# A change to a kernel

A Trainium2 kernel in raw Bass. Each change is traced through the code before it is run; then its result is given, and at the end why.

## The inputs

From the reference program:

~~~python
D_MODEL = 1024
BATCH = 1
SEQ = 256
DEPTH = 2
HEAD_DIM = 64
Q_BLOCK = 128
A_HEADS = 4
A_QK = A_HEADS * 2 * HEAD_DIM
A_V = A_HEADS * 2 * HEAD_DIM
B_HEADS = 8
B_W = B_HEADS * HEAD_DIM
GRID_W = 64
NA_ROWS_MAX = 8
NA_COLS = 16
C_HEADS = 8
C_W = C_HEADS * HEAD_DIM
C_CONFIGS = ((128, 1), (512, 4), (2048, 16))
T5_BUCKETS = 32
T5_MAX_DIST = 1024
T5_HEADS = A_HEADS + C_HEADS
D_FF = 2816
N_BRANCH = 3
IN_SPLITS = [A_QK, A_QK, A_V, B_W, B_W, B_W, C_W, C_W, C_W]
IN_COLS = sum(IN_SPLITS) + N_BRANCH * D_MODEL
EPS = 1e-6
kernel_name = "hybrid_gated_diff_na_dilated_encoder"
_drawn_inputs = setup_inputs
def setup_inputs(seed: int = 0) -> dict:
    key = jax.random.key(seed)
    ks = jax.random.split(key, 26)
    nrm = lambda k, shape, s: jax.random.normal(k, shape, jnp.float32) * s
    gain = lambda k, shape: 1.0 + 0.05 * jax.random.normal(k, shape, jnp.float32)
    D = D_MODEL
    return {
        "x": nrm(ks[0], (BATCH, SEQ, D), 1.0),
        "g_ff1": gain(ks[1], (DEPTH, D)),
        "w1_ff1": nrm(ks[2], (DEPTH, D, D_FF), D ** -0.5),
        "w3_ff1": nrm(ks[3], (DEPTH, D, D_FF), D ** -0.5),
        "w2_ff1": nrm(ks[4], (DEPTH, D_FF, D), D_FF ** -0.5),
        "g_mix": gain(ks[5], (DEPTH, D)),
        "w_in": nrm(ks[6], (DEPTH, D, IN_COLS), D ** -0.5),
        "lam_q1": nrm(ks[7], (DEPTH, HEAD_DIM), 0.1),
        "lam_k1": nrm(ks[8], (DEPTH, HEAD_DIM), 0.1),
        "lam_q2": nrm(ks[9], (DEPTH, HEAD_DIM), 0.1),
        "lam_k2": nrm(ks[10], (DEPTH, HEAD_DIM), 0.1),
        "subln_g": gain(ks[11], (DEPTH, 2 * HEAD_DIM)),
        "na_rpb": nrm(ks[12], (DEPTH, B_HEADS, 2 * NA_ROWS_MAX - 1, 2 * NA_COLS - 1), 0.5),
        "t5_table": nrm(ks[13], (T5_BUCKETS, T5_HEADS), 0.5),
        "w_br_a": nrm(ks[14], (DEPTH, A_V, D), A_V ** -0.5),
        "w_br_b": nrm(ks[15], (DEPTH, B_W, D), B_W ** -0.5),
        "w_br_c": nrm(ks[16], (DEPTH, C_W, D), C_W ** -0.5),
        "w_o": nrm(ks[17], (DEPTH, D, D), D ** -0.5),
        "g_ff2": gain(ks[18], (DEPTH, D)),
        "w1_ff2": nrm(ks[19], (DEPTH, D, D_FF), D ** -0.5),
        "w3_ff2": nrm(ks[20], (DEPTH, D, D_FF), D ** -0.5),
        "w2_ff2": nrm(ks[21], (DEPTH, D_FF, D), D_FF ** -0.5),
        "g_final": gain(ks[22], (D,)),
    }
def setup_inputs(seed=0):
    import zlib
    import numpy as np
    out = dict(_drawn_inputs(seed))
    spreads = {}
    factors = {'lam_q2': 5.341}
    for name, (base, spread) in spreads.items():
        noise = np.random.default_rng([zlib.crc32(name.encode()), seed]).standard_normal(out[name].shape)
        drawn = base * np.exp(spread * noise) if base else spread * noise
        out[name] = __import__('jax').numpy.asarray(drawn.astype(out[name].dtype))
    for name, factor in factors.items():
        out[name] = (out[name] * factor).astype(out[name].dtype)
    return out
~~~

## The kernel

This version passes the check below. Parts that the changes do not touch are left out, as marked.

~~~python
from contextlib import ExitStack
import math
import concourse.bass as bass
from concourse import mybir
F32 = mybir.dt.float32
F32R = mybir.dt.float32r
ALU = mybir.AluOpType
ACT = mybir.ActivationFunctionType
P = 128
D = 1024
S = 256
DEPTH = 2
DFF = 2816
TILES = S // P
KC = D // P
FC = 256
CHUNKS = DFF // FC
DH = 64
HEADS_W = 512
BLK = HEADS_W // P
A_HEADS, B_HEADS, C_HEADS = 4, 8, 8
GRID_W, NA_COLS, NA_ROWS = 64, 16, 8
EPS = 1e-6
BIG = 1e30
BC, BB, BA = 0, 1, 2
UCOLS = 2048
SLOTS = 3
# ... lines 28 to 41 left out
PAIRS = 12
OT_AT = {4: [(BC, 0)], 6: [(BC, 1)], 9: [(BB, 0)], 10: [(BB, 1)], 14: [(BA, 0), (BA, 1)]}
G_FF1, G_MIX, G_FF2, G_NEXT, SUBLN, NEGLAM, NPAR = 0, 8, 16, 24, 32, 33, 34
T5_HEADS = A_HEADS + C_HEADS
GRID_H = S // GRID_W
assert (UNITS - U_WO - 1) % SLOTS == 0 and U_MIX % SLOTS == 0
RPB_ROWS, RPB_PITCH = TILES * GRID_H, 128
MASK_AT = [6 + 3 * j for j in range(DEPTH * BLK + 1)]
# ... lines 50 to 62 left out
def map_columns(ap, other=False):
    return bass.AP(ap.tensor, ap.offset + (DH if other else 0), [list(ap.ap[0]), [S - DH if other else S + DH, 2], [P, TILES], [1, DH]])
def bcast(ap, n):
    return bass.AP(ap.tensor, ap.offset, [list(ap.ap[0]), list(ap.ap[-1]), [0, n]])
def build(nc, x_in, stream, params_in, lam_in, g_final, t5_table, rpb, c_ident, c_mask, c_onehot, c_lncount, out):
    with ExitStack() as ctx:
        def sb(name, shape, dt=F32):
            return ctx.enter_context(nc.sbuf_tensor(name, shape, dt))
# ... lines 71 to 73 left out
        whi = sb("whi", [P, SLOTS, UCOLS], F32R)
        wlo = sb("wlo", [P, SLOTS, UCOLS], F32R)
        x = sb("x", [P, TILES, D])
        xT = sb("xT", [P, KC, 2, S], F32R)
        xTh, xTl = xT[:, :, 0, :], xT[:, :, 1, :]
        nat = sb("nat", [P, 4, 512])
        silu = sb("silu", [P, TILES, FC])
        pTa = silu
        h = sb("h", [P, TILES, FC])
        h_flat, silu_flat = (part[:, :, :].rearrange("p a b -> p (a b)") for part in (h, silu))
        rms_row, rms_diag = h[:, 0, :], h[:, 1, :]
        ones = silu[:, 0, 0:P]
        hTh = sb("hTh", [P, 2, S], F32R)
        hTl = sb("hTl", [P, 2, S], F32R)
        vh, vl = hTh, hTl
        hTh_last = sb("hTh_last", [P, 2, S], F32R)
        hTl_last = sb("hTl_last", [P, 2, S], F32R)
        qkT = sb("qkT", [P, 3, 2, BLK, S])
        pairh, pairl = hTh_last, hTl_last
        merged = qkT[:, BC, :, :, :].rearrange("p a b s -> p a (b s)")
        v = sb("v", [P, 3, TILES, HEADS_W])
        gate = sb("gate", [P, 2, TILES, D])
        bias = sb("bias", [P, 2, 2, TILES, S])
        sneg = sb("sneg", [P, 2, TILES, S])
        probs = sb("probs", [P, 2, TILES, S])
        pTh = sb("pTh", [P, 2, TILES, S], F32R)
        pTl = sb("pTl", [P, 2, TILES, S], F32R)
        o = sb("o", [P, TILES, HEADS_W])
        ff_row, ff_diag, ff_ones = o[:, 0, 0:S], o[:, 0, S:2 * S], o[:, 1, 0:P]
        oTh = sb("oTh", [P, BLK, S], F32R)
        oTl = sb("oTl", [P, BLK, S], F32R)
# ... lines 105 to 111 stand in the diff
        sumsq = sb("sumsq", [P, TILES])
        meansq = sb("meansq", [P, TILES])
        rstd = sb("rstd", [P, 3, TILES])
        negmax = sb("negmax", [P, 2, TILES])
        den = sb("den", [P, 2, TILES])
        warm_in = sneg[:, 0, 0, :].bitcast(mybir.dt.bfloat16)
# ... lines 118 to 130 left out
        bank = [ctx.enter_context(nc.psum_tensor(f"bank{i}", [P, 512], F32)) for i in range(8)]
        t5_rows = nc.dram_tensor("t5_rows", [T5_HEADS, 512], F32, kind="Internal").ap()
        masked = nc.dram_tensor("masked", [DEPTH * BLK, P, 2 * TILES * S], F32, kind="Internal").ap()
# ... lines 134 to 137 left out
        tail_done, tail_x, tail_square, tail_mean, tail_rstd, x_times_g, out0_ready, out1_early, out1_late = map(
            sem, ("tail_done", "tail_x", "tail_square", "tail_mean", "tail_rstd", "x_times_g", "out0_ready", "out1_early", "out1_late"))
        ident_landed, params_landed, const_landed, mask_landed, lam_landed, t5_stored, gfin_landed, out_stored = map(
            sem, ("ident_landed", "params_landed", "const_landed", "mask_landed", "lam_landed", "t5_stored", "gfin_landed", "out_stored"))
        bias_landed = [sem(f"bias_landed{i}") for i in range(2)]
        masked_stored = sem("masked_stored")
        half_done, unit_used, quarter_turned, h_turned, scores_ready, probs_turned, pv_done, o_turned, t5_product, y_done, row_product = map(
            sem, ("half_done", "unit_used", "quarter_turned", "h_turned", "scores_ready", "probs_turned",
# ... lines 146 to 155 left out
        ff_diag_ready, ff_row_product, ff_row_ready, ff_ones_set, half_copied, summed, a_scaled = map(
            sem, ("ff_diag_ready", "ff_row_product", "ff_row_ready", "ff_ones_set", "half_copied", "summed", "a_scaled"))
# ... lines 158 to 177 left out
        def n_summed(l, f, c, blk):
            return c * BLK + ((2 * l + f) * (CHUNKS - 1) * BLK - BLK + blk + 1)
# ... lines 180 to 185 left out
        def n_bias(l, s):
            per = {BC: 2, BB: 1, BA: 1}
            return 16 * DEPTH * BLK + l * (16 * sum(per[q // 4] for q in range(s % 2, PAIRS, 2))) + 16 * sum(per[q // 4] for q in range(s % 2, s + 1, 2))
# ... lines 189 to 195 left out
        def product_banks(j):
            first = 2 if j > PAIRS + 2 and j % 2 else 0
# ... lines 198 to 200 left out
        def _(sp):
# ... lines 202 to 206 left out
            def load_unmasked(j):
                l, blk, ring = j // BLK, j % BLK, j % 2
# ... lines 209 to 219 left out
            def load_bias(l, s):
                b, blk, ring = s // 4, s % 4, s % 2
                if b == BB:
                    sp.dma_start(bias[:, ring, :, :, :].rearrange("p m t k -> p (m t k)"), masked[l * BLK + blk, :, :]).then_inc(bias_landed[ring], 16)
# ... lines 224 to 228 left out
            def load_piece(u, k):
                cols = slice(k * 512, (k + 1) * 512)
                landed = raw_landed[slot_of(u)] if k == 3 else piece_landed[3 * u + k]
                sp.dma_start(raw[:, slot_of(u), cols], stream[u, :, cols]).then_inc(landed, 16)
# ... lines 233 to 245 left out
            for l in range(DEPTH):
                for u in range(3 if l == 0 else 1, U_MIX - 2):
                    load(l, u)
                    if l == 0 and u in MASK_AT:
# ... lines 250 to 252 left out
                        if j < DEPTH * BLK:
                            load_unmasked(j)
                sp.wait_ge(t5_stored, 16)
                sp.wait_ge(masked_stored, 16 * DEPTH * BLK)
# ... lines 257 to 269 left out
            sp.dma_start(out[0, P:S, 512:D], nat[:, 3, :]).then_inc(out_stored, 16)
            sp.wait_ge(out_stored, 48)
        @block.gpsimd
        def _(pool):
# ... lines 274 to 279 left out
            def inverse_rms(l, j):
                pool.wait_ge(meansq_ready, n_norm(l, j))
                pool.tensor_tensor(rstd[:, 0, :], meansq[:, :], minus_half[:, 0:TILES], ALU.pow).then_inc(pool_pow, 1)
                pool.wait_ge(pool_pow, n_norm(l, j))
                one = rstd[:, 0, :]
                both = bass.AP(one.tensor, one.offset, [list(one.ap[0]), [0, 2], [1, TILES]])
                pool.tensor_tensor(rstd[:, 1:3, :], both, factors[:, :, :], ALU.mult).then_inc(rstd_ready, 1)
# ... lines 287 to 292 left out
            pool.tensor_tensor(products, pairs[:, :, 0, :], pairs[:, :, 1, :], ALU.mult).then_inc(lam_step, 1)
            width, step = DH, 1
            while width > 1:
                width //= 2
                pool.wait_ge(lam_step, step)
                dst = products[:, :, 0:width] if width > 1 else lam_dot[:, :].rearrange("p (a d) -> p a d", d=1)
                pool.tensor_tensor(dst, products[:, :, 0:width], products[:, :, width:2 * width], ALU.add).then_inc(lam_step, 1)
# ... lines 300 to 303 left out
            for l in range(DEPTH):
                pool.wait_ge(lam_step, step)
                neglam = params[:, l, NEGLAM:NEGLAM + 1]
# ... lines 307 to 309 left out
                pool.tensor_scalar(neglam, neglam, -lam_init(l), None, ALU.add).then_inc(setup_done, 1)
                subln = params[:, l, SUBLN:SUBLN + 1]
                pool.tensor_scalar(subln, subln, 1.0 - lam_init(l), None, ALU.mult).then_inc(setup_done, 1)
            for l in range(DEPTH):
                if l:
                    inverse_rms(l, 0)
                if l == 0:
                    pool.wait_ge(mask_landed, 16)
                    for j in range(DEPTH * BLK):
                        pool.wait_ge(bias_landed[j % 2], 32 * (j // 2 + 1))
                        tiles = bias[:, j % 2, :, :, :].rearrange("p m t k -> p (m t) k")
                        every = bass.AP(mask[:, :].tensor, mask[:, :].offset, [list(mask[:, :].ap[0]), [0, 2 * TILES], [1, S]])
                        pool.tensor_tensor(tiles, tiles, every, ALU.add).then_inc(bias_masked, 1)
# ... lines 323 to 326 left out
                pool.wait_ge(a_mean, l + 1)
                pool.tensor_tensor(a_rstd[:, :], a_meansq[:, :], minus_half[:, :], ALU.pow).then_inc(a_rstd_ready, 1)
                inverse_rms(l, 2)
                pool.memset(ff_ones, 1.0).then_inc(ff_ones_set, 1)
            for t in range(TILES):
                pool.wait_ge(tail_mean, t + 1)
# ... lines 333 to 340 stand in the diff
                if l * UNITS + u >= DEPTH * UNITS:
                    return
                s = slot_of(u)
                act.wait_ge(unit_used, n_unit(l, before_in_slot(u), i) + CREDIT)
                act.wait_ge(raw_landed[s], n_landed(l, u, i))
                act.activation(whi[:, s, :], raw[:, s, :], ACT.Copy).then_inc(hi_ready, 1)
            def piece_to_hi(u, k):
                s, cols = slot_of(u), slice(k * 512, (k + 1) * 512)
                act.wait_ge(raw_landed[s] if k == 3 else piece_landed[3 * u + k], 16)
                act.activation(whi[:, s, cols], raw[:, s, cols], ACT.Copy).then_inc(hi_ready if k == 3 else piece_hi, 1)
            def quarter(l, inst, q):
                t, n = q % 2, q // 2
                dst = xTh[:, 4 * n:4 * n + 4, t * P:(t + 1) * P]
# ... lines 354 to 359 left out
                act.activation(dst, src.rearrange("p (a b) -> p a b", a=4), ACT.Copy).then_inc(quarter_hi, 1)
            def squares(l, inst):
                for t in range(TILES):
# ... lines 363 to 366 left out
                    act.activation((probs, sneg)[t][:, :, :, :].rearrange("p a b c -> p (a b c)"), x[:, t, :], ACT.Square,
                                   accum_out=sumsq[:, t:t + 1]).then_inc(squared, 1)
# ... lines 369 to 371 left out
            def h_to_hi(l, f, c, down_done=None):
# ... lines 373 to 375 left out
                act.activation((hTh_last if down_done is None else hTh)[:, :, :], h[:, :, :], ACT.Copy).then_inc(h_hi, 1)
            def first_silu(l, f, u):
                for t in range(TILES):
                    if t == 0:
                        act.wait_ge(half_done, n_unit(l, u))
                    else:
                        act.wait_ge(unit_used, n_unit(l, u) + CREDIT)
                    act.activation(silu[:, t, :], bank[t][:, 0:FC], ACT.Silu, scale=rstd[:, 0, t:t + 1]).then_inc(silu_done, 1)
            def copy_halves(l, f, c, u, i):
                for blk in range(BLK):
                    if blk == 0:
                        act.wait_ge(half_done, n_unit(l, u, i))
                    if blk == 2:
                        act.wait_ge(unit_used, n_unit(l, u, i) + CREDIT)
                        act.wait_ge(h_split, n_chunk(l, f, c - 1))
                    part = slice(blk % 2 * S, (blk % 2 + 1) * S)
                    act.activation((h_flat if blk >= 2 else silu_flat)[:, part], bank[4 + blk][:, S:2 * S], ACT.Copy).then_inc(half_copied, 1)
# ... lines 393 to 401 left out
            def later_quarters(l, inst, u):
# ... lines 403 to 412 left out
                else:
# ... lines 414 to 416 left out
                    to_hi(l, u)
            def ffn(l, f, u0, j, following):
                to_hi(l, u0 + 3)
                act.wait_ge(rstd_ready, n_norm(l, j))
                act.activation(warm[:, :], factors[:, 0, :], ACT.Silu)
                first_silu(l, f, u0 + 1)
                to_hi(l, u0 + 4)
                def chunk(c, u, i, first=False, last=False):
                    if first:
                        first_h_to_hi(l, f)
                    else:
                        h_to_hi(l, f, c - 1, down_done=n_unit(l, u - 1, i))
# ... lines 429 to 437 stand in the diff
                    chunk(i + 2, u0 + 5, i)
                chunk(CHUNKS - 1, u0 + 3 * CHUNKS - 4, 0, last=True)
                if l < DEPTH - 1 or following != NEXT:
                    quarter(l, following, 0)
                    quarter(l, following, 1)
            def pair_to_hi(l, s):
# ... lines 444 to 453 left out
            for l in range(DEPTH):
# ... lines 455 to 458 left out
                def branch(b):
                    for p in range(3):
                        u = U_QKV + 2 * p
                        to_hi(l, u + 3, b * 2)
                        if p == 0:
                            for t in range(TILES):
                                if t == 0:
                                    act.wait_ge(half_done, n_unit(l, u + 1, b * 2))
                                else:
                                    act.wait_ge(unit_used, n_unit(l, u + 1, b * 2) + CREDIT)
                                act.activation(v[:, b, t, :], bank[t][:, :], ACT.Copy, scale=rstd[:, 0, t:t + 1]).then_inc(v_out, 1)
                        to_hi(l, u + 4, b * 2)
# ... lines 471 to 477 left out
                for j in range(len(MIX) + 4):
                    u = U_MIX + j
                    kind, b, n, a = MIX[j] if j < len(MIX) else ("wo", 0, 0, 0)
                    if kind == "gate" and a == 1:
                        for t in range(TILES):
                            if t == 0:
                                act.wait_ge(half_done, n_unit(l, u))
                            else:
                                act.wait_ge(unit_used, n_unit(l, u) + CREDIT)
                            act.activation(gate[:, b % 2, t, n * 512:(n + 1) * 512], bank[t][:, :], ACT.Tanh,
                                           scale=rstd[:, 1, t:t + 1]).then_inc(gate_ready, 1)
# ... lines 489 to 493 left out
                    for w in due[:1]:
                        to_hi(l, w)
# ... lines 496 to 504 left out
                    if j < PAIRS:
                        if j >= 1:
                            act.wait_ge(probs_turned, n_probs_turned(l, j - 1, 0 if j - 1 >= 8 else 1))
                        for m in range(2):
                            act.wait_ge(biased, l * 24 + 2 * j + m + 1)
                            for t in range(TILES):
                                e = act.activation(probs[:, m, t, ::-1], sneg[:, m, t, :], ACT.Exp, scale=-1.0,
                                                   bias=negmax[:, m, t:t + 1], accum_out=den[:, m, t:t + 1])
                            e.then_inc(exp_done, 1)
                    for b2, half in OT_AT.get(j, []):
# ... lines 515 to 519 left out
                            act.wait_ge(unit_used, n_unit(l, U_MIX + 9) + CREDIT)
                        dst, src = o_parts(b2, half)[0], o_turns(b2, half)
                        act.activation(dst, src, ACT.Copy, **({"scale": params[:, l, SUBLN:SUBLN + 1]} if b2 == BA else {})).then_inc(o_hi, 1)
                    for w in due[1:]:
                        to_hi(l, w)
                later_quarters(l, 3, U_FFN2 + 2)
# ... lines 526 to 535 stand in the diff
            act.wait_ge(x_times_g, 3)
            act.wait_ge(tail_rstd, 2)
            act.activation(nat[:, 2, :], gate[:, 1, 1, 0:512], ACT.Copy, scale=tail_scale[:, 1:2]).then_inc(out1_early, 1)
            act.wait_ge(out1_early, 1)
            act.dma_start(out[0, P:S, 0:512], nat[:, 2, :]).then_inc(out_stored, 16)
        @block.tensor
        def _(pe):
            def three(dst, sh, sl, mh, ml, start, stop):
                pe.matmul(dst, sh, mh, start=start, stop=False)
                pe.matmul(dst, sh, ml, start=False, stop=False)
                return pe.matmul(dst, sl, mh, start=False, stop=stop)
            def opening_unit(u, k0, dst, start, stop, order, turn_at=None, turn=None):
                s, q0 = slot_of(u), k0 // 2
                split_waited, piece_waited = set(), set()
                for at, (k, t) in enumerate(order):
                    if at == turn_at:
                        turn()
                    cols, w = slice(t * P, (t + 1) * P), slice(k * 512, (k + 1) * 512)
                    sh, sl, mh, ml = xTh[:, k0 + k, cols], xTl[:, k0 + k, cols], whi[:, s, w], wlo[:, s, w]
                    if t not in split_waited:
                        pe.wait_ge(quarter_hi, n_quarter(0, 0, q0 + t))
                    if k not in piece_waited:
                        if k < 3:
                            pe.wait_ge(piece_hi, 3 * u + k + 1)
# ... lines 560 to 574 stand in the diff
                        last.then_inc(half_done if t == 0 else unit_used, 1)
            def unit_rows(l, u, i, th, tl, k0, dst, start, stop, before=(None, None), mid=None, pieces=False):
                s = slot_of(u)
                if not pieces:
                    pe.wait_ge(unit_split, n_unit(l, u, i) + CREDIT)
                for t in range(TILES):
# ... lines 581 to 584 left out
                    for k in range(4):
# ... lines 586 to 590 left out
                        cols, w = slice(t * P, (t + 1) * P), slice(k * 512, (k + 1) * 512)
                        last = three(dst[t], th[:, k0 + k, cols], tl[:, k0 + k, cols], whi[:, s, w], wlo[:, s, w],
                                     start and k == 0, stop and k == 3)
                    last.then_inc(half_done if t == 0 else unit_used, 1)
# ... lines 595 to 614 left out
                    turn_quarter(l, inst, 3)
                return go
            def ffn(l, f, u0, inst, following):
                ab = [bank[0][:, :], bank[1][:, :]]
                opening = l == f == 0
                def up_columns(c, u, i, a, first=False):
# ... lines 621 to 645 stand in the diff
                    for t in range(TILES):
                        for j in range(2):
                            last = pe.transpose(bank[2][:, j * S + t * P:j * S + (t + 1) * P], h[:, t, j * P:(j + 1) * P], ident[:, :])
                    last.then_inc(h_turned, 1)
                def row_of_rstd():
                    pe.wait_ge(ff_ones_set, l + f + 1)
                    pe.wait_ge(ff_diag_ready, 2 * l + f + 1)
                    for t in range(TILES):
                        w = slice(t * P, (t + 1) * P)
                        last = pe.matmul(bank[3][:, w], ff_ones, ff_diag[:, w], start=True, stop=True)
                    last.then_inc(ff_row_product, 1)
                def down_to_tail(c, u):
                    s = slot_of(u)
                    pe.wait_ge(unit_split, n_unit(l, u) + CREDIT)
# ... lines 660 to 670 stand in the diff
                    th, tl = (hTh_last, hTl_last) if last_chunk else (hTh, hTl)
                    pe.wait_ge(unit_split, n_unit(l, u, i) + CREDIT)
                    pe.wait_ge(h_split, n_chunk(l, f, c))
                    for n in range(2):
                        for t in range(TILES):
                            for j in range(2):
                                cols, w = slice(t * P, (t + 1) * P), slice(j * D + n * 512, j * D + (n + 1) * 512)
                                last = three(bank[2 * n + t][:, :], th[:, j, cols], tl[:, j, cols], whi[:, s, w], wlo[:, s, w],
                                             start and j == 0, stop and j == 1)
                                if last_chunk and (n, t, j) == (1, 0, 0):
                                    turn_quarter(l, following, 1)
                            if last_chunk and t == 0:
                                last.then_inc(y_done, 1)
                        last.then_inc(half_done if n == 0 else unit_used, 1)
# ... lines 685 to 691 stand in the diff
                    unit_rows(l, u0, 0, xTh, xTl, 0, ab, True, False, before=(split(l, inst, 0), split(l, inst, 1)), mid=later_quarters(l, inst))
                    unit_rows(l, u0 + 1, 0, xTh, xTl, 4, ab, False, True, before=(split(l, inst, 2), split(l, inst, 3)))
                up_columns(1, u0 + 2, 0, 0, first=True)
                turn_first_h()
                row_of_rstd()
                if opening:
                    pe.wait_ge(const_landed, 48)
                    pe.matmul(bank[1][0:T5_HEADS, :], t5_sb[:, :], v[0:32, 0, 0, :], start=True, stop=True).then_inc(t5_product, 1)
                up_columns(1, u0 + 3, 0, 1, first=True)
# ... lines 701 to 703 left out
                down(0, u0 + 4, 0, True, False)
# ... lines 705 to 708 left out
                with pe.Fori(0, CHUNKS - 3) as i:
                    chunk(i + 2, u0 + 5, i)
                chunk(CHUNKS - 1, u0 + 3 * CHUNKS - 4, 0)
                if l == DEPTH - 1 and f == 1:
                    down_to_tail(CHUNKS - 1, u0 + 3 * CHUNKS - 1)
                else:
                    down(CHUNKS - 1, u0 + 3 * CHUNKS - 1, 0, False, True)
# ... lines 716 to 722 left out
            for l in range(DEPTH):
                ffn(l, 0, U_FFN1, 0, 1)
                u = U_QKV
                def unit_columns(u, i, k0, p, start, stop):
                    s = slot_of(u)
                    pe.wait_ge(unit_split, n_unit(l, u, i) + CREDIT)
                    for blk in range(BLK):
                        dst = bank[2 * p + blk // 2][:, blk % 2 * S:(blk % 2 + 1) * S]
                        for k in range(4):
                            w = slice(k * 512 + blk * P, k * 512 + (blk + 1) * P)
                            last = three(dst, whi[:, s, w], wlo[:, s, w], xTh[:, k0 + k, :], xTl[:, k0 + k, :],
                                         start and k == 0 and blk % 2 == 0, stop and k == 3 and blk % 2 == 1)
                        if blk == 1:
                            last.then_inc(half_done, 1)
                    last.then_inc(unit_used, 1)
                def branch(b, first=False):
                    dst = [bank[0][:, :], bank[1][:, :]]
                    if first:
                        unit_rows(l, u, 0, xTh, xTl, 0, dst, True, False, before=(split(l, 1, 0), split(l, 1, 1)), mid=later_quarters(l, 1))
                        unit_rows(l, u + 1, 0, xTh, xTl, 4, dst, False, True, before=(split(l, 1, 2), split(l, 1, 3)))
                        pe.wait_ge(ones_set, l + 1)
                        pe.wait_ge(diag_ready, l + 1)
                        for t in range(TILES):
                            w = slice(t * P, (t + 1) * P)
                            last = pe.matmul(bank[6][:, w], ones, rms_diag[:, w], start=True, stop=True)
                        last.then_inc(row_product, 1)
                    else:
                        pe.wait_ge(v_out, l * 6 + b * 2)
                        unit_rows(l, u, b * 2, xTh, xTl, 0, dst, True, False)
                        unit_rows(l, u + 1, b * 2, xTh, xTl, 4, dst, False, True)
                    for p in (1, 2):
                        if not first:
# ... lines 755 to 757 left out
                branch(0, first=True)
                for b in (1, 2):
                    branch(b)
                def scores(s):
# ... lines 762 to 765 left out
                    for t in range(TILES):
                        for m in range(2):
                            if s and t == 0:
                                pe.wait_ge(biased, l * 24 + 2 * (s - 1) + m + 1)
                            rows = slice(DH * m, DH * m + DH)
                            dst = bank[2 + m][:, t * S:(t + 1) * S]
                            cols = slice(t * P, (t + 1) * P)
# ... lines 773 to 792 left out
                def values(s):
                    b, blk = s // 4, s % 4
# ... lines 795 to 804 left out
                    else:
                        pe.wait_ge(pT_split, l * 16 + 2 * s + 2)
                        pe.wait_ge(v_split, l * 8 + s + 1)
                        if b == BB and blk % 2 == 0:
                            pe.wait_ge(o_split, l * 6 + blk // 2 + 1)
# ... lines 810 to 817 left out
                def turn_o(half):
# ... lines 819 to 821 left out
                    for k in range(2):
                        blk = 2 * half + k
# ... lines 824 to 870 left out
        def _(dve):
# ... lines 872 to 874 left out
            dve.wait_ge(params_landed, 16)
            def piece_to_lo(u, k):
                s, cols = slot_of(u), slice(k * 512, (k + 1) * 512)
# ... lines 878 to 883 left out
            def to_lo(l, u, i=0):
# ... lines 885 to 888 left out
                dve.tensor_tensor(wlo[:, s, :], raw[:, s, :], whi[:, s, :].bitcast(F32), ALU.subtract).then_inc(unit_split, 1)
            def scale_quarter(l, inst, q):
                g = {0: G_FF1, 1: G_MIX, 3: G_FF2, NEXT: G_NEXT}[inst] + 4 * (q // 2)
                dve.wait_ge(quarter_turned, n_quarter(l, inst, q))
                dve.tensor_tensor(nat[:, q, :].rearrange("p (a b) -> p a b", a=4),
                                  bank[6 + q % 2][:, :].rearrange("p (a b) -> p a b", a=4),
                                  bcast(params[:, l % DEPTH, g:g + 4], P), ALU.mult).then_inc(quarter_scaled, 1)
            def split_quarter(l, inst, q):
                t, n = q % 2, q // 2
                src = bank[6 + q % 2][:, :] if inst == 2 else nat[:, q, :]
                cols = (slice(None), slice(4 * n, 4 * n + 4), slice(t * P, (t + 1) * P))
# ... lines 900 to 907 left out
            def mean_squares(l, j):
                dve.wait_ge(squared, n_norm(l, j) * 2)
                dve.tensor_scalar(meansq[:, :], sumsq[:, :], 1.0 / D, EPS, ALU.mult, ALU.add).then_inc(meansq_ready, 1)
            def residual(q, after_ffn=False):
                t, n = q % 2, q // 2
                w = slice(n * 512, (n + 1) * 512)
                dve.scalar_tensor_tensor(out=x[:, t, w], in0=bank[q][:, :], scalar=rstd[:, 1, t:t + 1] if after_ffn else 0.5, in1=x[:, t, w], op0=ALU.mult,
                                         op1=ALU.add).then_inc(quarter_ready, 1)
# ... lines 916 to 923 left out
            def first_h(l, f, j):
# ... lines 925 to 928 left out
                for t in range(TILES):
                    dve.wait_ge(silu_done, n_first(l, f, t))
                    dve.tensor_tensor(h[:, t, :], bank[t][:, FC:2 * FC], silu[:, t, :], ALU.mult).then_inc(gated, 1)
            def sum_halves(l, f, c):
                for blk in range(BLK):
                    dve.wait_ge(half_copied, n_summed(l, f, c, blk))
                    part = slice(blk % 2 * S, (blk % 2 + 1) * S)
                    sums = (h_flat if blk >= 2 else silu_flat)[:, part]
                    dve.tensor_tensor(sums, bank[4 + blk][:, 0:S], sums, ALU.add).then_inc(summed, 1)
                dve.wait_ge(summed, n_summed(l, f, c, 1))
                row = bass.AP(ff_row.tensor, ff_row.offset, [list(ff_row.ap[0]), [0, 2], list(ff_row.ap[-1])])
                dve.tensor_tensor(silu[:, :, :], silu[:, :, :], row, ALU.mult).then_inc(a_scaled, 1)
            def gate_later(l, f, c):
                dve.wait_ge(silu_done, n_later(l, f, c))
                dve.wait_ge(summed, n_summed(l, f, c, 3))
                dve.tensor_tensor(h_flat, h_flat, silu_flat, ALU.mult).then_inc(gated, 1)
# ... lines 945 to 962 left out
            def ffn(l, f, u0, j, following):
# ... lines 964 to 966 left out
                def chunk(c, u, i, first=False, last=False):
                    if first:
                        first_h_to_lo(l, f)
                        dve.wait_ge(ff_row_product, 2 * l + f + 1)
                        dve.tensor_copy(ff_row, bank[3][:, 0:S]).then_inc(ff_row_ready, 1)
# ... lines 972 to 974 left out
                    if first and l == f == 0:
                        dve.wait_ge(t5_product, 1)
                        dve.tensor_tensor(v[0:T5_HEADS, 1, 0, :], bank[1][0:T5_HEADS, :], v[0:T5_HEADS, 0, 1, :], ALU.add).then_inc(t5_biased, 1)
# ... lines 978 to 996 left out
                dve.wait_ge(half_done, n_unit(l, u))
# ... lines 998 to 1013 left out
            for l in range(DEPTH):
# ... lines 1015 to 1022 left out
                def evacuate_qk(b, c):
# ... lines 1024 to 1026 left out
                    for m in range(2):
                        if m == 0:
                            dve.wait_ge(half_done, n_unit(l, u, b * 2))
# ... lines 1030 to 1032 left out
                        dve.scalar_tensor_tensor(out=qkT[:, b, c, 2 * m:2 * m + 2, :], in0=src if c == 0 else src[:, :, ::-1],
                                                 scalar=DH ** -0.5 if c == 0 else 1.0, in1=row, op0=ALU.mult,
                                                 op1=ALU.mult).then_inc(qk_ready, 1)
# ... lines 1036 to 1039 left out
                def branch(b, first=False):
                    for p in range(3):
                        u = U_QKV + 2 * p
                        to_lo(l, u + 3, b * 2)
                        if first and p == 0:
                            dve.wait_ge(row_product, l + 1)
                            dve.tensor_copy(rms_row, bank[6][:, 0:S]).then_inc(row_ready, 1)
# ... lines 1047 to 1054 left out
                def add_branch(b, n, u):
# ... lines 1056 to 1058 left out
                    for t in range(TILES):
                        if t == 0:
                            dve.wait_ge(half_done, n_unit(l, u))
# ... lines 1062 to 1064 left out
                        dve.scalar_tensor_tensor(out=merged[:, t, w] if b == BC else nat[:, 2 * n + t, :],
                                                 in0=gate[:, b % 2, t, w], scalar=1.0, in1=product_banks(u - U_MIX)[t], op0=ALU.add,
                                                 op1=ALU.mult).then_inc(branch_read, 1)
# ... lines 1068 to 1071 left out
                    for t in range(TILES):
                        dve.wait_ge(branch_read, n_branch(l, b, n, t))
                        add = dve.tensor_tensor(merged[:, t, w], merged[:, t, w], nat[:, 2 * n + t, :], ALU.add)
                        add.then_inc(quarter_ready if b == BA else branch_added, 1)
# ... lines 1076 to 1088 left out
                def split_o(j):
                    for b2, half in OT_AT.get(j, []):
                        hi, lo = o_parts(b2, half)
                        dve.wait_ge(o_hi, l * 6 + 2 * b2 + half + 1)
                        dve.scalar_tensor_tensor(out=lo, in0=o_turns(b2, half), scalar=params[:, l, SUBLN:SUBLN + 1] if b2 == BA else 1.0,
                                                 in1=hi.bitcast(F32), op0=ALU.mult, op1=ALU.subtract).then_inc(o_split, 1)
                def read_values(s):
# ... lines 1096 to 1099 left out
                    for t in range(TILES):
                        r = dve.tensor_tensor_reduce(out=junk[:, t, :], in0=o[:, t, w], in1=o[:, t, w], scale=1.0, scalar=0.0,
                                                     op0=ALU.mult, op1=ALU.add, accum_out=a_sumsq[:, t, s - 4 * BA:s - 4 * BA + 1])
# ... lines 1103 to 1111 left out
                for j in range(len(MIX) + 4):
                    u = U_MIX + j
                    kind, b, n, a = MIX[j] if j < len(MIX) else ("wo", 0, 0, 0)
                    if j == PAIRS + 2:
                        dve.wait_ge(a_rstd_ready, l + 1)
                        oa = o[:, :, :].rearrange("p t (a b) -> p (t a) b", b=P)
                        dve.tensor_tensor(oa, oa, bcast(a_rstd[:, :], P), ALU.mult).then_inc(a_normed, 1)
# ... lines 1119 to 1126 left out
                    if j == PAIRS + 1:
                        dve.wait_ge(a_squared, l * 4 + 4)
                        dve.tensor_scalar(a_meansq[:, :], a_sumsq[:, :, :].rearrange("p a b -> p (a b)"), 1.0 / P, EPS, ALU.mult,
                                          ALU.add).then_inc(a_mean, 1)
# ... lines 1131 to 1143 left out
                    if j < PAIRS:
# ... lines 1145 to 1147 left out
                        if j < 8:
                            dve.wait_ge(rden_ready, l * 12 + j + 1)
                            for m in range(2):
                                for t in range(TILES):
                                    w = dve.tensor_scalar(probs[:, m, t, :], probs[:, m, t, :], r[:, m, t:t + 1], None, ALU.mult)
                                w.then_inc(normed, 1)
                        else:
                            dve.wait_ge(rden_ready, l * 12 + j + 1)
                            dve.tensor_scalar(lrden[:, :], r[:, 1, :], params[:, l, NEGLAM:NPAR], None, ALU.mult)
                            for t in range(TILES):
                                w = dve.tensor_scalar(probs[:, 0, t, :], probs[:, 0, t, :], r[:, 0, t:t + 1], None, ALU.mult)
                            w.then_inc(a_premix, 1)
                            dve.wait_ge(a_premix, l * 4 + (j - 8) + 1)
                            for t in range(TILES):
                                w = dve.scalar_tensor_tensor(out=probs[:, 0, t, :], in0=probs[:, 1, t, :], scalar=lrden[:, t:t + 1],
                                                             in1=probs[:, 0, t, :], op0=ALU.mult, op1=ALU.add)
# ... lines 1164 to 1167 left out
                    if j == len(MIX) + 1:
                        dve.wait_ge(half_done, n_unit(l, u))
# ... lines 1170 to 1172 left out
                    if j == len(MIX) + 3:
                        dve.wait_ge(half_done, n_unit(l, u))
                        residual(2)
                        scale_quarter(l, 3, 1)
                        split_quarter(l, 3, 1)
                        dve.wait_ge(unit_used, n_unit(l, u) + CREDIT)
# ... lines 1179 to 1208 stand in the diff
def shape_constants():
    import numpy as np
    delta = 255 - np.arange(511)
    n = np.abs(delta)
    large = 8 + (np.log(np.maximum(n, 1).astype(np.float32) / 8) / math.log(1024 / 8) * 8).astype(np.int32)
    bucket = np.where(delta > 0, 16, 0) + np.where(n < 8, n, np.minimum(large, 15))
# ... lines 1215 to 1221 left out
    key_col = (GRID_W - 1 - np.arange(S) % GRID_W)[None]
    mask = np.where((key_col >= start) & (key_col < start + NA_COLS), 0, -BIG).astype(np.float32)
    return np.eye(P, dtype=np.float32), mask, onehot, lncount
def weight_stream(w):
# ... lines 1226 to 1228 left out
    for l in range(DEPTH):
# ... lines 1230 to 1232 left out
        def ffn(u, w1, w3, w2):
            def up(c, a):
                cols = slice(c * FC, (c + 1) * FC)
                return rows(np.concatenate([w1[:, cols], w3[:, cols]], 1), a)
            def down(c):
                return w2[c * FC:(c + 1) * FC].reshape(2, P, D).transpose(1, 0, 2).reshape(P, UCOLS)
# ... lines 1239 to 1241 left out
            for k, m in enumerate(units + [down(CHUNKS - 1)]):
# ... lines 1243 to 1246 left out
        first = {BA: 0, BB: 3 * HEADS_W, BC: 6 * HEADS_W}
        for b in (BC, BB, BA):
            for c in (2, 0, 1):
                for a in range(2):
                    c0 = first[b] + c * HEADS_W
                    stream[u] = rows(w_in[:, c0:c0 + HEADS_W], a)
                    u += 1
        which = {BA: 0, BB: 1, BC: 2}
        for kind, b, n, a in MIX:
            if kind == "gate":
                c0 = 9 * HEADS_W + which[b] * D + n * 512
                stream[u] = rows(w_in[:, c0:c0 + 512], a)
# ... lines 1259 to 1266 left out
def kernel(**inputs):
# ... lines 1268 to 1274 left out
    params = np.concatenate([gains, w["subln_g"][:, None]], 1).transpose(2, 0, 1)
    lam = np.stack([w["lam_q1"], w["lam_k1"], w["lam_q2"], w["lam_k2"]], 1)
    rpb = np.zeros((DEPTH, 2, B_HEADS, TILES, GRID_H, RPB_PITCH), np.float32)
    for half in range(2):
        for t in range(TILES):
            first = GRID_H - 1 - (2 * t + half) + NA_ROWS - 1
            rpb[:, half, :, t, :, 48:48 + 2 * NA_COLS - 1] = w["na_rpb"][:, :, first:first - GRID_H:-1, ::-1]
    eye, mask, onehot, lncount = shape_constants()
    arrays = {"x": w["x"], "stream": weight_stream(w), "params": params, "lam": lam, "g_final": w["g_final"],
# ... lines 1284 to 1294 left out
~~~

## The check

Each version is built for the chip and then run in the instruction-level simulator with its race detector on. The run must end, and the outputs must be finite and agree with the reference within bounds. A version can fail by a data race, a semaphore race, a deadlock, NaN or inf, wrong values, a read of memory that it has not written, or a refusal by the build. The simulator fills memory that was never written with NaN and refuses most reads of bytes that still belong to an earlier tile.

## Change 1, to the kernel above

~~~diff
--- before.py
+++ after.py
@@ -105,7 +105,7 @@
         ident = sb("ident", [P, P])
         mask = sb("mask", [P, S])
         params = sb("params", [P, DEPTH, NPAR])
-        tail_sums = sb("tail_sums", [P, 4])
+        tail_sums = sb("tail_sums", [P, 5])
         tail_means = sb("tail_means", [P, TILES])
         tail_scale = sb("tail_scale", [P, TILES])
         t5_sb = sb("t5_sb", [32, T5_HEADS])
@@ -333,8 +333,8 @@
                 pool.tensor_tensor(tail_scale[:, t:t + 1], tail_means[:, t:t + 1], minus_half[:, 0:1], ALU.pow).then_inc(tail_rstd, 1)
         @block.scalar
         def _(act):
+            act.dma_start(params[:, :, 0:NEGLAM], params_in).then_inc(params_landed, 16)
             act.dma_start(raw[:, slot_of(0), 0:512], stream[0, :, 0:512]).then_inc(piece_landed[0], 16)
-            act.dma_start(params[:, :, 0:NEGLAM], params_in).then_inc(params_landed, 16)
             act.wait_ge(half_set, 3)
             act.activation(warm[:, :], factors[:, 0, :], ACT.Silu)
             def to_hi(l, u, i=0):
@@ -429,9 +429,9 @@
                     to_hi(l, u + 3, i)
                     copy_halves(l, f, c, u + 1, i)
                     later_silu(l, f, c)
-                    to_hi(l, u + 4, i)
                     if last:
                         h_to_hi(l, f, c)
+                    to_hi(l, u + 4, i)
                     to_hi(l, u + 5, i)
                 chunk(1, u0 + 2, 0, first=True)
                 with act.Fori(0, CHUNKS - 3) as i:
@@ -526,10 +526,10 @@
                 if l == DEPTH - 1:
                     act.dma_start(gate[:, 0, 0, :], bass.AP(g_final.tensor, 0, [[0, P], [1, D]])).then_inc(gfin_landed, 16)
                 ffn(l, 1, U_FFN2, 2, NEXT)
-            for k, (t, n) in enumerate([(0, 0), (0, 1), (1, 0)]):
+            for k, (t, c0, width) in enumerate([(0, 0, 512), (0, 512, 512), (1, 0, 512), (1, 512, 256)]):
                 act.wait_ge(tail_x, k + 1)
-                act.activation((probs[:, 0], probs[:, 1], sneg[:, 0])[k].rearrange("p a b -> p (a b)"), x[:, t, n * 512:(n + 1) * 512], ACT.Square,
-                               scale=D ** -0.5, accum_out=tail_sums[:, k:k + 1]).then_inc(tail_square, 1)
+                act.activation((probs[:, 0], probs[:, 1], sneg[:, 0], sneg[:, 1])[k].rearrange("p a b -> p (a b)")[:, 0:width],
+                               x[:, t, c0:c0 + width], ACT.Square, scale=D ** -0.5, accum_out=tail_sums[:, k:k + 1]).then_inc(tail_square, 1)
             act.wait_ge(x_times_g, 2)
             act.wait_ge(tail_rstd, 1)
             act.activation(nat[:, 0:2, :].rearrange("p a b -> p (a b)"), gate[:, 1, 0, :], ACT.Copy, scale=tail_scale[:, 0:1]).then_inc(out0_ready, 1)
@@ -560,15 +560,17 @@
                         else:
                             pe.wait_ge(hi_ready, n_unit(0, u))
                     pe.matmul(dst[t], sh, mh, start=start and k == 0, stop=False)
+                    if t in split_waited:
+                        pe.matmul(dst[t], sl, mh, start=False, stop=False)
                     if k not in piece_waited:
                         if k < 3:
                             pe.wait_ge(piece_split, 3 * u + k + 1)
                         else:
                             pe.wait_ge(unit_split, n_unit(0, u) + CREDIT)
-                    pe.matmul(dst[t], sh, ml, start=False, stop=False)
+                    last = pe.matmul(dst[t], sh, ml, start=False, stop=stop and k == 3)
                     if t not in split_waited:
                         pe.wait_ge(quarter_split, n_quarter(0, 0, q0 + t))
-                    last = pe.matmul(dst[t], sl, mh, start=False, stop=stop and k == 3)
+                        last = pe.matmul(dst[t], sl, mh, start=False, stop=stop and k == 3)
                     split_waited.add(t)
                     piece_waited.add(k)
                     if k == 3:
@@ -621,25 +623,49 @@
                     s, by_piece = slot_of(u), opening and first and a == 0
                     if not by_piece:
                         pe.wait_ge(unit_split, n_unit(l, u, i) + CREDIT)
-                    steps = [(k, blk) for k in range(4) for blk in range(BLK)]
-                    for k, blk in steps:
-                        if by_piece and blk == 0:
+                    def with_high(k, blk, start, stop):
+                        w = slice(k * 512 + blk * P, k * 512 + (blk + 1) * P)
+                        return pe.matmul(bank[4 + blk][:, :], whi[:, s, w], xT[:, 4 * a + k, :, :].rearrange("p a s -> p (a s)"), start=start, stop=stop)
+                    def with_low(k, blk, stop):
+                        w = slice(k * 512 + blk * P, k * 512 + (blk + 1) * P)
+                        return pe.matmul(bank[4 + blk][:, 0:S], wlo[:, s, w], xT[:, 4 * a + k, 0, :], start=False, stop=stop)
+                    if by_piece:
+                        for k in range(4):
                             if k < 3:
                                 pe.wait_ge(piece_split, 3 * u + k + 1)
                             else:
                                 pe.wait_ge(unit_split, n_unit(l, u) + CREDIT)
-                        if a == 0 and k == 0 and not first:
-                            pe.wait_ge(summed, n_summed(l, f, c - 1, blk))
-                        w = slice(k * 512 + blk * P, k * 512 + (blk + 1) * P)
-                        both = xT[:, 4 * a + k, :, :].rearrange("p a s -> p (a s)")
-                        ends = a == 1 and k == 3
-                        if not ends:
-                            pe.matmul(bank[4 + blk][:, :], whi[:, s, w], both, start=a == 0 and k == 0, stop=False)
-                        last = pe.matmul(bank[4 + blk][:, 0:S], wlo[:, s, w], xT[:, 4 * a + k, 0, :], start=False, stop=False)
-                        if ends:
-                            last = pe.matmul(bank[4 + blk][:, :], whi[:, s, w], both, start=False, stop=True)
-                        if (k, blk) == (3, 1):
-                            last.then_inc(half_done, 1)
+                            for blk in range(BLK):
+                                with_high(k, blk, k == 0, False)
+                            for blk in range(BLK):
+                                last = with_low(k, blk, False)
+                                if (k, blk) == (3, 1):
+                                    last.then_inc(half_done, 1)
+                    elif a == 0:
+                        for blk in range(BLK):
+                            if not first:
+                                pe.wait_ge(summed, n_summed(l, f, c - 1, blk))
+                            for k in range(4):
+                                with_high(k, blk, k == 0, False)
+                        for blk in range(BLK):
+                            for k in range(4):
+                                last = with_low(k, blk, False)
+                            if blk == 1:
+                                last.then_inc(half_done, 1)
+                    else:
+                        for blk in range(BLK):
+                            if blk % 2:
+                                for k in range(4):
+                                    with_low(k, blk, False)
+                                for k in range(4):
+                                    last = with_high(k, blk, False, k == 3)
+                            else:
+                                for k in range(4):
+                                    with_high(k, blk, False, False)
+                                for k in range(4):
+                                    last = with_low(k, blk, k == 3)
+                            if blk == 1:
+                                last.then_inc(half_done, 1)
                     last.then_inc(unit_used, 1)
                 def turn_first_h():
                     pe.wait_ge(gated, n_first(l, f, 1))
@@ -660,11 +686,14 @@
                     pe.wait_ge(h_split, n_chunk(l, f, c))
                     for t in range(TILES):
                         for n in range(2):
-                            for j in range(2):
-                                cols, w = slice(t * P, (t + 1) * P), slice(j * D + n * 512, j * D + (n + 1) * 512)
-                                last = three(bank[2 * n + t][:, :], hTh_last[:, j, cols], hTl_last[:, j, cols], whi[:, s, w], wlo[:, s, w],
-                                             False, j == 1)
-                            last.then_inc(tail_done, 1)
+                            width = 256 if t == n == 1 else 512
+                            for c0 in range(0, 512, width):
+                                for j in range(2):
+                                    cols, w = slice(t * P, (t + 1) * P), slice(j * D + n * 512 + c0, j * D + n * 512 + c0 + width)
+                                    dst = bank[4][:, 0:width] if c0 else bank[2 * n + t][:, 0:width]
+                                    last = three(dst, hTh_last[:, j, cols], hTl_last[:, j, cols], whi[:, s, w], wlo[:, s, w],
+                                                 c0 > 0 and j == 0, j == 1)
+                                last.then_inc(tail_done, 1)
                 def down(c, u, i, start, stop):
                     last_chunk = stop
                     s = slot_of(u)
@@ -685,7 +714,7 @@
                         if last_chunk and n == 0:
                             turn_quarter(l, following, 0)
                 if opening:
-                    opening_unit(u0, 0, ab, True, False, [(0, 0), (0, 1), (1, 0), (1, 1), (2, 0), (2, 1), (3, 0), (3, 1)],
+                    opening_unit(u0, 0, ab, True, False, [(0, 0), (1, 0), (0, 1), (1, 1), (2, 0), (2, 1), (3, 0), (3, 1)],
                                  turn_at=4, turn=later_quarters(l, inst))
                     opening_unit(u0 + 1, 4, ab, False, True, [(0, 0), (0, 1), (1, 0), (1, 1), (2, 0), (3, 0), (2, 1), (3, 1)])
                 else:
@@ -1179,30 +1208,33 @@
                         residual(3)
                 later_quarters(l, 3, 2, U_FFN2 + 2)
                 ffn(l, 1, U_FFN2, 2, NEXT)
-            def tail_residual(k, t, n):
-                w = slice(n * 512, (n + 1) * 512)
+            def tail_residual(k, t, c0, width, y):
+                w = slice(c0, c0 + width)
                 dve.wait_ge(tail_done, k)
-                dve.scalar_tensor_tensor(out=x[:, t, w], in0=bank[2 * n + t][:, :], scalar=rstd[:, 1, t:t + 1], in1=x[:, t, w], op0=ALU.mult,
-                                         op1=ALU.add).then_inc(tail_x, 1)
+                dve.scalar_tensor_tensor(out=x[:, t, w], in0=bank[y][:, 0:width], scalar=rstd[:, 1, t:t + 1],
+                                         in1=x[:, t, w], op0=ALU.mult, op1=ALU.add).then_inc(tail_x, 1)
                 dve.wait_ge(tail_x, k)
             def times_g(t, n):
                 w = slice(n * 512, (n + 1) * 512)
                 dve.tensor_tensor(gate[:, 1, t, w], x[:, t, w], gate[:, 0, 0, w], ALU.mult).then_inc(x_times_g, 1)
             dve.wait_ge(gfin_landed, 16)
-            tail_residual(1, 0, 0)
+            tail_residual(1, 0, 0, 512, 0)
             times_g(0, 0)
-            tail_residual(2, 0, 1)
+            tail_residual(2, 0, 512, 512, 2)
             times_g(0, 1)
-            tail_residual(3, 1, 0)
+            tail_residual(3, 1, 0, 512, 1)
             dve.wait_ge(tail_square, 2)
             dve.scalar_tensor_tensor(out=tail_means[:, 0:1], in0=tail_sums[:, 0:1], scalar=EPS, in1=tail_sums[:, 1:2], op0=ALU.add,
                                      op1=ALU.add).then_inc(tail_mean, 1)
             times_g(1, 0)
-            tail_residual(4, 1, 1)
-            dve.tensor_tensor_reduce(out=silu[:, :, :].rearrange("p a b -> p (a b)"), in0=x[:, 1, 512:D], in1=x[:, 1, 512:D],
-                                     scale=1.0 / D, scalar=EPS, op0=ALU.mult, op1=ALU.add, accum_out=tail_sums[:, 3:4]).then_inc(tail_square, 1)
+            tail_residual(4, 1, 512, 512, 3)
+            tail_residual(5, 1, 768, 256, 4)
             dve.wait_ge(tail_square, 4)
-            dve.tensor_tensor(tail_means[:, 1:2], tail_sums[:, 2:3], tail_sums[:, 3:4], ALU.add).then_inc(tail_mean, 1)
+            dve.scalar_tensor_tensor(out=tail_sums[:, 4:5], in0=tail_sums[:, 2:3], scalar=EPS, in1=tail_sums[:, 3:4], op0=ALU.add,
+                                     op1=ALU.add).then_inc(tail_square, 1)
+            dve.wait_ge(tail_square, 5)
+            dve.tensor_tensor_reduce(out=silu[:, 0, :], in0=x[:, 1, 768:D], in1=x[:, 1, 768:D], scale=1.0 / D, scalar=tail_sums[:, 4:5],
+                                     op0=ALU.mult, op1=ALU.add, accum_out=tail_means[:, 1:2]).then_inc(tail_mean, 1)
             dve.wait_ge(tail_rstd, 2)
             dve.scalar_tensor_tensor(out=nat[:, 3, :], in0=x[:, 1, 512:D], scalar=tail_scale[:, 1:2], in1=gate[:, 0, 0, 512:D],
                                      op0=ALU.mult, op1=ALU.mult).then_inc(out1_late, 1)
~~~

### Trace

1. The diff, hunk by hunk.
- H1: `tail_sums` grows from [P,4] to [P,5].
- H2: ACT issues the `params` DMA before the `raw` piece DMA.
- H3: ACT `chunk` puts `h_to_hi(l, f, c)` before `to_hi(l, u + 4, i)` on the last chunk.
- H4: ACT tail squares go from three to four; the fourth is (t=1, columns 512:768) into `sneg[:, 1]` and `tail_sums[:, 3]`; touches `tail_x`, `tail_square`.
- H5: `opening_unit` reorders the three matmuls per step in banks 0 and 1.
- H6: `up_columns` regroups the matmuls into banks 4 to 7, with new `stop` placement; touches `summed`, `half_done`, `unit_used`.
- H7: `down_to_tail` splits (t=1, n=1) into bank 3 columns 0:256 and bank 4 columns 0:256; `tail_done` counts to 5.
- H8: the order list of the first `opening_unit` swaps (0,1) and (1,0).
- H9: DVE tail: five `tail_residual` calls, new sums into `tail_sums[:, 4]` and `tail_means[:, 1]`.

2. H1 adds 4 bytes per partition. swaps two DMAs with separate semaphores and destinations. Neither changes a dependency.

3. H3. On the last chunk ACT now waits inside `h_to_hi` before producing the hi half of unit u+4. With c=10, u = u0+29, so u+4 = u0+33, the unit that follows `down` at u0+32. Does `h` of chunk 10 need the split of u+4? It needs units u, u+1 on PE and the DVE gate. A cycle would exist if DVE ran `to_lo(u+4)` before `gate_later`. The DVE chunk order (lines 972 to 996) is left out, so this cannot be settled from the printed lines.

4. H5 and H8. Order (k,t): (0,0): `sh,mh` with start, then `sh,ml`, wait `quarter_split`, `sl,mh`. (1,0): t=0 is in `split_waited`, so `sl,mh` runs at once on an already awaited `xTl`; `piece_hi` 3u+2 was awaited above it, and `piece_split` is awaited before `ml`. (0,1): `start and k == 0` opens bank 1; k=0 is already awaited. At k=3, t is always in `split_waited` in both lists, so `sh,ml` is the last matmul, and it carries `stop` and the increment. Every step keeps three products, and each bank starts once.

5. H6, values and counts. For a=0, each bank 4+blk gets `with_high(0, blk, True, False)` first, over all 512 columns, then three highs and four lows. The wait `summed >= n_summed(l, f, c-1, blk)` still stands before each bank's start. `half_done` and `unit_used` are each incremented once per unit. For a=1, `half_done` follows blk 1 and covers banks 4 and 5, because matmuls complete in program order per the Trainium skill, TensorE: Matmul & The Clock Gate. After `half_done`, ACT reads banks 4 and 5 while PE writes 6 and 7, so no bank is shared.

6. H6, stop flags. For even blk, the group ends with `with_low(3, blk, True)` on columns 0:S only, so no matmul with `stop` writes columns S:2S. The old code deferred a full-width matmul for this. The Trainium skill, PSUM — Partial Sum Buffer, states that `last_mm` acts like a plain accumulate and that a synchronised read in mid-group is allowed. The values in both halves are complete when read. Whether groups are tracked per column is not printed.

7. H7, bank 3. For t=n=1, width=256. c0=0: dst `bank[3][:, 0:256]`, start False, adding chunk 10 to the sum of chunks 0 to 9; `tail_done` becomes 4. c0=256: dst `bank[4][:, 0:256]`, start at j=0, holding chunk 10 alone for output columns 768:1024; `tail_done` becomes 5. Chunks 0 to 9 for those columns remain in `bank[3][:, 256:512]`.

8. Is the partial in bank 3 lost? `tail_residual(4, 1, 512, 512, 3)` has width 512. It adds `rstd * bank[3][:, 0:512]` to x columns 512:1024, which is the full sum for 512:768 and chunks 0 to 9 for 768:1024. `tail_residual(5, 1, 768, 256, 4)` adds chunk 10 from bank 4. The residual is linear in the bank, so the total is right. The second call follows `dve.wait_ge(tail_x, 4)`, which orders its read of x after the first write. The last PE write to bank 3 is covered by `tail_done >= 4`, and PE then writes bank 4 only.

9. Is bank 4 free when PE restarts it? Its last readers are ACT `copy_halves` (columns S:2S, blk 0) and DVE `sum_halves` (columns 0:S) for chunk 10. The DVE add waits `half_copied`, and `dve.wait_ge(summed, n_summed(l, f, c, 1))` passes on DVE before `a_scaled`. That leads to the silu, `gate_later`, `h_hi`, then the low split and `h_split`. PE waits `h_split >= n_chunk(l, f, c)` at the head of `down_to_tail`, which closes it through the data chain of `h`. The low-split lines themselves are left out.

10. H4. Square k=3 waits `tail_x >= 4` and reads `x[:, 1, 512:768]`. DVE residual 5 writes 768:1024, a disjoint range. The output `sneg[:, 1]` flattens to 512 columns, sliced to 256, matching the input. `squares(l, 2)` on ACT last wrote `sneg` whole, long before and covered by `squared`. `tail_x` reaches 4 and 5 from DVE alone, in order.

11. `tail_square`. Increments 1 to 4 now come from ACT alone. DVE waits for 4, which covers `tail_sums[:, 2]` and `[:, 3]`, writes `[:, 4]`, increments to 5 and waits for 5. The DVE increment cannot arrive before the fourth ACT one, so each wait value has one meaning. `tail_square >= 2` is met only by ACT's second.

12. The mean for t=1. `tail_sums[2]` covers 0:512 and `[3]` covers 512:768, each divided by D through `scale=D ** -0.5` before Square. Column 4 adds EPS once. The reduce covers 768:1024 with `scale=1.0 / D` and seeds with `scalar`, the role EPS had as a constant. The seed is now a [P,1] fp32 SBUF operand at partition 0. A per-partition pointer scalar is legal on VectorE; the Trainium skill does not say whether this builder call accepts one here. x 768:1024 is final after `tail_x >= 5`. `silu[:, 0, :]` is [P,256], matching. `tail_mean` reaches 2 as Pool expects, and column 1 of `tail_means` is written before Pool reads it.

13. Outputs. `times_g(1, 0)` is the third `x_times_g` increment, unchanged. `nat[:, 3, :]` reads x 512:1024 after both residuals and `tail_rstd >= 2`. No tail wait points backwards: ACT waits `tail_x` 4, DVE supplies it before waiting `tail_square` 4.

14. Weighing. No printed line shows a fault. The riskiest new access is the PE restart of bank 4 in `down_to_tail`, closed by `pe.wait_ge(h_split, n_chunk(l, f, c))`. The full-width read of bank 3 is closed by `dve.wait_ge(tail_done, k)` at k=4. Remaining risks rest on unseen matter: the pointer seed at build, the partial `stop` flags, and the DVE order behind H3. The version should pass.

Verdict before the run: it passes the check (chance of passing: 66 in 100).

### Result

The version passed the check.

## Why change 1 passed

A near version failed with a data race:

~~~text
PsumBankConflict: PSUM bank conflict (core 0): DVE READ(bank3) and the earlier PE WRITE(bank3) both use PSUM bank 3, partitions 0-31, and nothing orders them: the earlier instruction is PE instruction #7164 and engine DVE is only synchronized with PE instructions through #7158.
Prior Instruction I-7302 :  PE Matmult out=[dt.float32@bank3_set+256:[[512, 128], [1, 256]]] in=[dt.float32r@whi_set+5888:[[6144, 128], [1, 256]], dt.float32r@hTl_last_set+384:[[512, 128], [1, 128]]] start_tensor_calc=False stop_tensor_calc=True tile_size=(128, 128) tile_position=(0, 0)  update:S[tail_done]++1
[cut]
~~~

From that version to this one:

~~~diff
--- before.py
+++ after.py
@@ -691,6 +691,7 @@
                                 for j in range(2):
                                     cols, w = slice(t * P, (t + 1) * P), slice(j * D + n * 512 + c0, j * D + n * 512 + c0 + width)
-                                    last = three(bank[2 * n + t][:, c0:c0 + width], hTh_last[:, j, cols], hTl_last[:, j, cols], whi[:, s, w],
-                                                 wlo[:, s, w], False, j == 1 and c0 + width == 512)
+                                    dst = bank[4][:, 0:width] if c0 else bank[2 * n + t][:, 0:width]
+                                    last = three(dst, hTh_last[:, j, cols], hTl_last[:, j, cols], whi[:, s, w], wlo[:, s, w],
+                                                 c0 > 0 and j == 0, j == 1)
                                 last.then_inc(tail_done, 1)
                 def down(c, u, i, start, stop):
@@ -1208,8 +1209,8 @@
                 later_quarters(l, 3, 2, U_FFN2 + 2)
                 ffn(l, 1, U_FFN2, 2, NEXT)
-            def tail_residual(k, t, c0, width):
+            def tail_residual(k, t, c0, width, y):
                 w = slice(c0, c0 + width)
                 dve.wait_ge(tail_done, k)
-                dve.scalar_tensor_tensor(out=x[:, t, w], in0=bank[2 * (c0 // 512) + t][:, c0 % 512:c0 % 512 + width], scalar=rstd[:, 1, t:t + 1],
+                dve.scalar_tensor_tensor(out=x[:, t, w], in0=bank[y][:, 0:width], scalar=rstd[:, 1, t:t + 1],
                                          in1=x[:, t, w], op0=ALU.mult, op1=ALU.add).then_inc(tail_x, 1)
                 dve.wait_ge(tail_x, k)
@@ -1218,15 +1219,15 @@
                 dve.tensor_tensor(gate[:, 1, t, w], x[:, t, w], gate[:, 0, 0, w], ALU.mult).then_inc(x_times_g, 1)
             dve.wait_ge(gfin_landed, 16)
-            tail_residual(1, 0, 0, 512)
+            tail_residual(1, 0, 0, 512, 0)
             times_g(0, 0)
-            tail_residual(2, 0, 512, 512)
+            tail_residual(2, 0, 512, 512, 2)
             times_g(0, 1)
-            tail_residual(3, 1, 0, 512)
+            tail_residual(3, 1, 0, 512, 1)
             dve.wait_ge(tail_square, 2)
             dve.scalar_tensor_tensor(out=tail_means[:, 0:1], in0=tail_sums[:, 0:1], scalar=EPS, in1=tail_sums[:, 1:2], op0=ALU.add,
                                      op1=ALU.add).then_inc(tail_mean, 1)
             times_g(1, 0)
-            tail_residual(4, 1, 512, 256)
-            tail_residual(5, 1, 768, 256)
+            tail_residual(4, 1, 512, 512, 3)
+            tail_residual(5, 1, 768, 256, 4)
             dve.wait_ge(tail_square, 4)
             dve.scalar_tensor_tensor(out=tail_sums[:, 4:5], in0=tail_sums[:, 2:3], scalar=EPS, in1=tail_sums[:, 3:4], op0=ALU.add,
~~~

The weakest place is the split tail in `down_to_tail`. At t = n = 1, PE increments `tail_done` to 4 after c0 = 0 and runs six more matmuls for c0 = 256 while DVE reads bank 3. The rule comes from the Trainium skill, PSUM — Partial Sum Buffer: two engines on one bank and quadrant collide even at disjoint columns. The line that keeps it right is `dst = bank[4][:, 0:width] if c0 else bank[2 * n + t][:, 0:width]`.

The near version wrote `bank[2 * n + t][:, c0:c0 + width]`, so both halves went to bank 3. The message shows I-7302 writing `bank3_set+256` over 256 columns with `tail_done` +1, the fifth increment. DVE was synchronized through #7158, six instructions before #7164, which fits `tail_done >= 4`. The read is therefore `tail_residual(4, 1, 512, 256)` on columns 0:256, the only tail read of bank 3 that waits for `tail_done >= 4` alone.

Values also hold. `c0 > 0 and j == 0` starts bank 4 afresh with chunk 10 alone. `tail_residual(4, 1, 512, 512, 3)` adds chunks 0 to 9 for columns 768:1024 from `bank[3]`, and `tail_residual(5, 1, 768, 256, 4)` adds chunk 10. Neither version was run on a chip.

The trace in hindsight. Steps 7 and 8 decided it: after `tail_done` reaches 4, PE writes bank 4 only, so the DVE read of bank 3 meets no writer, and the width-512 read keeps the partial sums. Step 10 names a call `squares(l, 2)` that is not printed: `squares` takes `inst`, and `scale_quarter` gives `G_FF2` to `inst` 3, not 2.

Steps 3, 9 and 10 rested partly on left-out lines: the DVE chunk order, the low-split lines behind `h_split`, and the other writers of `sneg`.

The pass settles, for the build and the simulator, the open doubts: no deadlock from the ACT reorder, no refusal of the `stop` on columns 0:S alone or of the seed `tail_sums[:, 4:5]`, and no race at the restart of bank 4.

To carry over. When a matmul output is split so that a reader starts on the first part early, check that the later matmuls write a different PSUM bank or quadrant, since disjoint columns do not separate them. Then check that any partial sum left in the old bank is still added once.
